# A change to a kernel

A Trainium2 kernel in raw Bass. Each change is traced through the code before it is run; then its result is given, and at the end why.

## The inputs

From the reference program:

~~~python
D_MODEL = 2048
BATCH = 1
SEQ = 256
DEPTH = 1
HEAD_DIM = 64
Q_BLOCK = 128
RMS_EPS = 1e-6
MASK_VALUE = -1e30
ALIBI_MAX_EXP = 8.0
FOX_HEADS = 7
NSA_HEADS = 8
NSA_KV_GROUPS = 2
NSA_CMP_LEN = 32
NSA_CMP_STRIDE = 16
NSA_SEL_BLOCK = 64
NSA_TOP_N = 16
NSA_WINDOW = 512
NSA_FORCE_SCORE = 1e4
DIL_CONFIGS = ((128, 1), (512, 4), (2048, 16))
DIL_HEADS_PER_GROUP = 3
DIL_HEADS = DIL_HEADS_PER_GROUP * len(DIL_CONFIGS)
DIFF_HEADS = 4
DIFF_QK_DIM = 64
DIFF_V_DIM = 2 * DIFF_QK_DIM
MIX_WIDTH = (FOX_HEADS + NSA_HEADS + DIL_HEADS) * HEAD_DIM + DIFF_HEADS * DIFF_V_DIM
D_FF = ((8 * D_MODEL + 3 * 256 - 1) // (3 * 256)) * 256
NSA_KV = NSA_KV_GROUPS * HEAD_DIM
N_IN = sum(w for _, w in IN_SPLITS)
CHUNK = 64
N_MEM = 256
NORM_EPS = 1e-6
NEG_INF = -1e30
A_HEADS = 8
A_HEAD_DIM = 128
A_WIDTH = A_HEADS * A_HEAD_DIM
A_LEFT_CHUNKS = 8
A_BAND = (A_LEFT_CHUNKS + 1) * CHUNK
REL_CLIP = 128
B_HEADS = 16
B_HEAD_DIM = 64
B_WIDTH = B_HEADS * B_HEAD_DIM
DECAY_LORA = 64
def setup_inputs(seed=0):
    out = dict(first_inputs(seed))
    for name, value in second_inputs(seed + 1).items():
        if name != "x":
            out[name + "_2"] = value
    return out
def setup_inputs(seed=0):
    import zlib
    import numpy as np
    out = dict(_drawn_inputs(seed))
    spreads = {}
    factors = {'norm_mix_g': 8.0,
     'norm_ffn_g': 7.757,
     'fox_f_bias': 3.138,
     'nsa_cmp_pos': 6.67,
     'diff_lambda': 3.861,
     'diff_subln_g': 8.0,
     'a_q_g_2': 8.0,
     'a_k_g_2': 8.0,
     'b_mu_w_2': 64.0,
     'b_k_k_2': 64.0,
     'b_k_a_2': 11.862,
     'b_ln_b_2': 22.434,
     'mem_norm_g_2': 8.0,
     'c_q_g_2': 8.0,
     'c_k_g_2': 8.0,
     'a_rel_bias_2': 8.0,
     'b_w2_2': 5.679,
     'b_ln_w_2': 4.788}
    for name, (base, spread) in spreads.items():
        noise = np.random.default_rng([zlib.crc32(name.encode()), seed]).standard_normal(out[name].shape)
        drawn = base * np.exp(spread * noise) if base else spread * noise
        out[name] = jnp.asarray(drawn.astype(out[name].dtype))
    for name, factor in factors.items():
        out[name] = (out[name] * factor).astype(out[name].dtype)
    return out
~~~

## The kernel

This version passes the check below. Parts that the changes do not touch are left out, as marked.

~~~python
import concourse.bass as bass
from concourse import mybir
from contextlib import ExitStack
import numpy as np
P = 128
SEQ = 256
TT = SEQ // P
D = 2048
KT = D // P
DH = 64
FOX, NSA, DIL, DIFF = 7, 8, 9, 4
N_CMP = 15
# ... lines 13 to 15 left out
CH = 512
LOAD = KT * CH
# ... lines 18 to 25 left out
N_ADA, N_EARLY, N_MID = 24, 8, 12
PLAN = {}
def plan_loads():
    at = 0
# ... lines 30 to 38 left out
    at = 0
# ... lines 40 to 47 left out
VEC = {}
N_VEC = place(VEC, ("c", 16), ("ada_b", 96), ("norm_mix", 16), ("norm_ffn", 16), ("norm_2", 16), ("mem_norm", 16),
# ... lines 50 to 52 left out
PAIRS = ([("fd", t, FD_Q + t, FD_K + t) for t in range(8)] + [("slc", t, NSA_Q + t, SLCK) for t in range(4)]
# ... lines 54 to 60 left out
UNIT_ORDER = [(qt, p) for qt, g in GROUP_SEQ for p in GROUPS[g]]
N_ATT = len(UNIT_ORDER)
# ... lines 63 to 127 left out
        first, first_low = (at_mm[v, 0], at_mm[v, 8]) if v < end else (len(order) - 1, len(order) - 1)
        for half in range(2):
# ... lines 130 to 139 left out
HOSTED = 4 * N_DENSE
HOSTED_LOADS = W_IN_ORDER[N_DENSE:]
HOSTED_UNITS = [(i, q, 4) for i in range(4) for q in range(4)] + [(4 + nb, q, 2) for nb in range(4) for q in range(2)]
# ... lines 143 to 145 left out
def plan_hosted():
# ... lines 147 to 164 left out
        first, first_low = (at_mm[v, 0], at_mm[v, 8]) if v < LAST_HOSTED else (N_STEPS - 1, N_STEPS - 1)
        for half in range(2):
# ... lines 167 to 169 left out
    for k, (i, q, of) in enumerate(HOSTED_UNITS):
        if q == of - 1:
            for m in range(TT):
                evict[min(at_mm[HOSTED + k, 12 * m + 11] + m, N_STEPS - 1)].append((i, m, HOSTED + k))
    return parts, high, low, evict
HOSTED_PE, HOSTED_HIGH, HOSTED_LOW, HOSTED_EVICT = plan_hosted()
# ... lines 176 to 185 stand in the diff
        n = 2 * t + j
        return N_ALIBI + N_DIL if n < FOX else N_ALIBI + n - FOX
    if kind == "diff":
# ... lines 189 to 196 left out
def constants():
# ... lines 198 to 216 left out
    end = np.arange(N_CMP) * CMP_STRIDE + CMP_LEN - 1
    dc = (np.arange(SEQ)[:, None] - end[None]).astype(np.float32)
# ... lines 219 to 226 stand in the diff
def rows(v):
    return np.broadcast_to(v.reshape(1, -1), (P, v.size))
# ... lines 229 to 232 left out
    at, r = 0, {}
# ... lines 234 to 251 left out
    def __init__(self, engine, semaphore, start=0):
        self.engine, self.semaphore, self.n = engine, semaphore, start
# ... lines 254 to 259 left out
def hybrid_blocks(nc, A, out):
    ctx = ExitStack()
    with ctx:
# ... lines 263 to 268 left out
        Wb = sb("weights", 2, LOAD)
        xT = sb("xT", KT, SEQ)
        h = sb("h", TT, D)
        xn = sb("xn", TT, D)
        arena = sb("arena", 22000)
        cst = sb("cst", N_CONST)
# ... lines 275 to 289 stand in the diff
        ident, ones, tri = const("ident"), const("ones"), const("tri")
        used_misc = [0]
        def small(n):
            a = used_misc[0]
# ... lines 294 to 300 stand in the diff
        at = 12288 + N_TAB * TAB_W
        cmp_tabs = arena[:, at:at + 8 * TT * N_CMP].rearrange("p (h m c) -> p h m c", h=8, m=TT)
# ... lines 303 to 310 stand in the diff
        vec = sb("vec", 16 + 96 + 64 + FOX + 256 + 128 + 64 + 128)
        def v_(name):
            a, n = VEC[name]
            return vec[:, a:a + n]
        g_row = arena[:, 14336:14336 + D]
        xT_flat = xT[:].rearrange("p k s -> p (k s)")
        g_row2, diag2 = xT_flat[:, 2048:4096], xT_flat[:, 0:2048].rearrange("p (k n) -> p k n", n=P)
        g_tmp2 = xn[:].rearrange("p m n -> p (m n)")[:, 0:1024].rearrange("p (m n) -> p m n", m=TT)
        g_tmp = arena[:, 16384:16384 + 1024].rearrange("p (m n) -> p m n", m=TT)
        diag = arena[:, 18432:18432 + 2048].rearrange("p (k n) -> p k n", n=P)
        def parts(name, byte, *shape):
            return nc.alloc_sbuf_tensor_at(name, [P, *shape], F32R, offset=byte)
        FFN_U, DOWN_U = unit_of(PLAN["ffn"][0]), unit_of(PLAN["down"][0])
        DOWN_K = KF // 4
        LO_A = 40
        h_hi = parts("h_high", at_byte["arena"], KF, SEQ)
        h_lo_a = parts("h_low_a", at_byte["arena"] + 4 * KF * SEQ, LO_A, SEQ)
# ... lines 328 to 332 left out
        def ada_piece(i):
            if i < 72:
                at = arena[:, 12288 + i % 3 * 1024:12288 + (i % 3 + 1) * 1024]
            elif i < 88:
                at = arena[:, (0, 1024, 4096)[i % 3]:(1024, 2048, 5120)[i % 3]]
            elif i < 8 * N_MID:
# ... lines 339 to 350 stand in the diff
        sums = small(2 * NPAIR * TT).rearrange("p (m i) -> p m i", m=TT)
# ... lines 352 to 368 left out
        ada_tmp = sb("ada_tmp", CH)
# ... lines 370 to 372 left out
        crow = arena[0:FOX, 20480:20480 + SEQ]
        ccol = fz
        fox_tabs = xn[:, 0, 1024:2048].rearrange("p (b j k) -> p b j k", b=2, j=2)
# ... lines 376 to 384 stand in the diff
            "lam_in", "lam_exp", "o_ready", "subln_ready", "diff_in", "g_diag", "g_sum", "g_row_ready",
# ... lines 386 to 394 left out
        s_ = S
        block = ctx.enter_context(nc.Block())
        def early_of(n):
            return (early2 if n % 2 else early), 2 * (n % 2), n // 2
# ... lines 399 to 402 left out
        SB, OBS1 = 2, (5, 7)
# ... lines 404 to 408 left out
        def tokens(at, n=W3):
# ... lines 410 to 499 left out
        def pool_block2(pool):
# ... lines 501 to 503 left out
            repeated(early_row, "final_g", 0, D).then_inc(s_["row_early"], 16)
# ... lines 505 to 507 left out
            repeated(final_row, "final_g", 0, D).then_inc(s_["final_in"], 16)
            pool.wait_ge(s_["mem_saved"], 16)
            pool.dma_start(arena[:, R0:R0 + TT * D], mem_dram).then_inc(s_["mem_in"], 16)
            pool.dma_start(vec[:, 176:176 + 512], A["vec2"][:, 0:512]).then_inc(s_["gain_in"], 16)
            pool.dma_start(ada_tmp[:, 0:256], A["vec2"][:, 512:768]).then_inc(s_["gain_in"], 16)
            pool.dma_start(mu_wa, A["vec2"][:, 768:769], allow_slow_non_contiguous=True).then_inc(s_["gain_in"], 16)
            pool.wait_ge(s_["x1_ready"], 2)
            pool.dma_start(x1_dram, HF).then_inc(s_["x1_saved"], 16)
            pool.dma_start(a_bias.rearrange("p h w -> p (h w)"), A["a_bias"]).then_inc(s_["bias_in"], 16)
            pool.wait_ge(s_["pv_read"], G0 + A_UNITS[-1][0] + 1)
            pool.dma_start(row_slot[3], A["w2a2"]).then_inc(s_["row_in3"], 16)
            for slot, i in ((4, 3), (0, 0), (1, 1), (2, 2)):
                repeated(row_slot[slot], "b_rows", i).then_inc(s_[f"row_in{slot}"], 16)
            pool.dma_start(b_cst, A["b_cst"]).then_inc(s_["bcst_in"], 16)
# ... lines 522 to 543 left out
            for r in CHUNKS:
                pool.dma_start(b_masks[r, 0:10 * DH].rearrange("p (l n) -> p l n", n=DH),
                               A["masks"][r].rearrange("p (l n) -> p l n", n=P)[:, :, r]).then_inc(s_["masks_in"], 16)
                a0 = CONST["ident"][0]
                pool.dma_start(ident2[r], A["const"][r, a0:a0 + P][:, r]).then_inc(s_["masks_in"], 16)
# ... lines 549 to 576 left out
        def act_block2(act, copy, final_squares, rounds, high, split_transposes, woven):
# ... lines 578 to 584 left out
            def read_c_q(i):
                act.wait_ge(s_["unit_done"], unit_of(PLAN["c_q"][0] + i, 3) + 1)
                copy(c_q[:, :, i * CH:(i + 1) * CH], psum[:, 2 * (i % 2):2 * (i % 2) + 2]).then_inc(s_["acc_free"], 1)
# ... lines 588 to 1568 left out
        def _(sp):
            sp.dma_start(vec[:], A["vec"][:, 0:vec.shape[1]]).then_inc(s_["vec_in"], 16)
            sp.dma_start(mem_x[:, 1], A["mem"][P:SEQ]).then_inc(s_["mem_in1"], 16)
            sp.dma_start(cst[:], A["const"]).then_inc(s_["const_in"], 16)
            for u in range(16):
# ... lines 1574 to 1577 left out
                if u == RING:
                    sp.dma_start(h[:], A["x"].rearrange("(m p) n -> p m n", p=P)).then_inc(s_["x_in"], 16)
# ... lines 1580 to 1597 left out
        def _(pool):
            pool.dma_start(mem_x[:, 0], A["mem"][0:P]).then_inc(s_["mem_in"], 16)
            for n in range(N_EARLY):
                buf, which, _ = early_of(n)
# ... lines 1602 to 1613 stand in the diff
            pool.wait_ge(s_["early_used"], 2 * N_EARLY)
            for i in range(3):
                piece(i)
# ... lines 1617 to 1622 stand in the diff
                    nc.gpsimd.dma_start(cmp_w1[half * DH:half * DH + DH], A["cmp_w1"]).then_inc(s_["w1_in"], 16)
                if i >= 20 and i % 6 == 2 and i <= 44:
                    c0, c1 = cuts[(i - 20) // 6], cuts[(i - 20) // 6 + 1]
                    nc.gpsimd.dma_start(arena[:, 12288 + c0:12288 + c1], A["tabs"][:, c0:c1]).then_inc(s_["tabs_in0"], 16)
                if i == 74:
                    pool.wait_ge(s_["piece_used"], 72)
                    nc.gpsimd.dma_start(arena[:, 12288:12288 + a], A["tabs"][:, 0:a]).then_inc(s_["tabs_in1"], 16)
                if i == 72:
                    pool.wait_ge(s_["scored"], 16)
                if i == 88:
                    pool.wait_ge(s_["piece_used"], 86)
                    pool.wait_ge(s_["unit_done"], HOSTED + 4 * len(HOSTED_LOADS))
                elif i >= 8 * N_MID:
                    pool.wait_ge(s_["piece_used"], i)
# ... lines 1637 to 1642 stand in the diff
        @block.scalar
        def _(act):
            step = Steps(act, s_["act_step"])
            rounds = [0]
            def copy(out_, in_, scale=1.0):
                return nc.scalar.activation(out_, in_, ACT.Copy, scale=scale)
# ... lines 1649 to 1671 left out
            def high(g):
# ... lines 1673 to 1675 left out
                copy(unit_hi[:, g % 2], ring[:, g % RING]).then_inc(s_["unit_high"], 1)
# ... lines 1677 to 1723 left out
            act.wait_ge(s_["const_in"], 16)
            for i in range(2):
# ... lines 1726 to 1731 stand in the diff
            act.wait_ge(s_["mem_in1"], 16)
            square_sums(mem_x, 0)
            read_transposes(KT, v_("mem_norm"), dst=memT)
            def read_mem(i):
                act.wait_ge(s_["mem_done"], 4 * i + 4)
                copy(mem_out[:, :, i * CH:(i + 1) * CH], psum[:, 2 * (i % 2):2 * (i % 2) + 2])\
                    .then_inc(s_["acc_free"], 1)
            read_mem(0)
# ... lines 1740 to 1750 stand in the diff
            for q in range(2, 4):
                split_transposes(KT // 4, z_hi, scale_col, mod[:, 0:16], first=q * 4)
                high(q)
            def projected(pos):
                i = W_IN_ORDER[pos]
                act.wait_ge(s_["unit_done"], 4 * pos + 4)
# ... lines 1757 to 1761 left out
                if i == 8:
                    act.wait_ge(s_["mem_saved"], 16)
                copy(tm[:, :, (i - 8) * CH:(i - 7) * CH], src).then_inc(s_["acc_free"], 1)
            for pos in range(N_DENSE):
                for q in range(4):
# ... lines 1767 to 1770 left out
                    if (pos, q) == (2, 3):
                        act.wait_ge(s_["acc_free"], acc + 4)
                        nc.scalar.activation(gate[:], tm[:, :, V_GATE:V_GATE + 24], ACT.Tanh, scale=0.5)\
                          .then_inc(s_["gate_exp"], 1)
# ... lines 1775 to 1779 left out
                    if (pos, q) == (3, 1):
                        act.wait_ge(s_["f_abs"], 1)
                        nc.scalar.activation(fe[:], fe[:], ACT.Exp).then_inc(s_["f_ln"], 1)
                        act.wait_ge(s_["f_ln"], 1)
                        nc.scalar.activation(fe[:], fe[:], ACT.Ln, bias=1.0).then_inc(s_["f_ln"], 1)
# ... lines 1785 to 1787 left out
                    if (pos, q) == (5, 0):
                        act.wait_ge(s_["crow_sum"], 1)
                        copy(crow, psum[0:FOX, TRB, 0:SEQ], scale=-1.0).then_inc(s_["crow_ready"], 1)
# ... lines 1791 to 1793 left out
                        copy(kcT[:], psum[:, OB, 0:N_CMP]).then_inc(s_["kc_ready"], 1)
# ... lines 1795 to 1807 left out
            def read_probT(n):
                nk = keys(n)
                act.wait_ge(s_["pt_sum"], n + 1)
# ... lines 1811 to 1814 left out
                copy(probT(n)[0:rows_, :, 0:w],
                     psum[0:rows_, TRB].rearrange("p (j k) -> p j k", j=2)[:, :, 0:w]).then_inc(s_["pt_ready"], 1)
# ... lines 1817 to 1819 left out
            def hosted_high(g, half):
# ... lines 1821 to 1824 left out
                copy(unit_hi[:, g % 2, c], ring[:, g % RING, c]).then_inc(s_["unit_high" if half else "hosted_half"], 1)
            def hosted_read(i, m, g):
# ... lines 1827 to 1832 left out
                if load is None:
                    act.wait_ge(s_["piece_used"], 88)
                    copy(fd_part[i - len(HOSTED_LOADS)][:, m], src).then_inc(s_["hosted_free"], 1)
                elif load >= 8:
                    w = W_IN_USED if load == 11 else CH
                    copy(tm[:, m, (load - 8) * CH:(load - 8) * CH + w], src[:, 0:w]).then_inc(s_["hosted_free"], 1)
# ... lines 1839 to 1841 left out
            def bank_round(r, bank):
                rounds[0] += 1
                act.wait_ge(s_["tr_ready"], rounds[0])
                copy(z_hi[:, 2 * r:2 * r + 2], psum[:, bank].rearrange("p (k s) -> p k s", k=2)).then_inc(s_["z_split"], 1)
# ... lines 1846 to 1868 left out
            def read_g_row(n):
                act.wait_ge(s_["g_sum"], n + 1)
                copy(g_row2 if n else g_row, psum[:, 4:8].rearrange("p b n -> p (b n)")).then_inc(s_["g_row_ready"], 1)
# ... lines 1872 to 1877 left out
                high(FFN_U + q)
# ... lines 1879 to 1885 stand in the diff
                i, u = divmod(v, 8)
# ... lines 1887 to 1902 left out
        def _(pe):
# ... lines 1904 to 1916 left out
            mm = nc.tensor.matmul
# ... lines 1918 to 1957 left out
            def split_product(name, first=0, count=None):
                base, n = PLAN[name]
                for i in range(first, first + (n - first if count is None else count)):
# ... lines 1961 to 1979 stand in the diff
            def mem_unit(u):
# ... lines 1981 to 1985 left out
                for m in range(TT):
                    for k in range(4):
                        ins = mm(psum[:, 2 * (i % 2) + m], memT[:, 4 * q + k, m * P:(m + 1) * P], w[:, k],
                                 start=(q == 0 and k == 0), stop=(q == 3 and k == 3), skip_group_check=True)
                ins.then_inc(s_["mem_done"], 1)
            def x_ready(c):
                if c == 0:
# ... lines 1993 to 2007 stand in the diff
                for v in range(2):
                    for l in range(CMP_LEN):
                        for g in range(2):
                            r = slice(g * DH, g * DH + DH)
# ... lines 2012 to 2017 left out
            for pos in range(1, N_DENSE):
                pe.wait_ge(s_["acc_free"], acc + pos + 1)
                for q in range(4):
                    if W_IN_ORDER[pos] < 8:
# ... lines 2022 to 2030 stand in the diff
                        pe.wait_ge(s_["logf_ready"], 1)
                        row = psum[0:FOX, TRB]
                        nc.tensor.matmul(row[:, 0:P], logf[:, 0], tri, start=True, stop=True)
                        nc.tensor.matmul(row[:, P:SEQ], logf[:, 0], ones, start=True, stop=False)
                        nc.tensor.matmul(row[:, P:SEQ], logf[:, 1], tri, start=False, stop=True)
                        col = psum[:, TRB, SEQ:SEQ + TT * FOX].rearrange("p (m i) -> p m i", m=TT)
                        nc.tensor.matmul(col[:, 0], tri, logf[:, 0], start=True, stop=True)
                        nc.tensor.matmul(col[:, 1], ones, logf[:, 0], start=True, stop=False)
                        nc.tensor.matmul(col[:, 1], tri, logf[:, 1], start=False, stop=True).then_inc(s_["crow_sum"], 1)
# ... lines 2040 to 2048 left out
            def scores(n):
                qt, p = UNIT_ORDER[n]
                kind, t, q, k = PAIRS[p]
                nk = keys(n)
                if n:
# ... lines 2054 to 2061 stand in the diff
                    pe.wait_ge(s_["kc_ready"], 2)
                if (qt, p) == (0, GROUPS[5][0]):
                    pe.wait_ge(s_["hosted_free"], 8)
                qs = slice(qt * P, qt * P + P)
# ... lines 2066 to 2077 left out
            def transpose_probs(n):
# ... lines 2079 to 2089 left out
                ins.then_inc(s_["pt_sum"], 1)
            def values(n):
                qt, p = UNIT_ORDER[n]
                kind, t, _, _ = PAIRS[p]
# ... lines 2094 to 2097 left out
                if p == GROUPS[g][0]:
                    if G >= 2:
# ... lines 2100 to 2107 stand in the diff
                    pe.wait_ge(s_["hosted_free"], 4)
                for j in range(2):
                    i = 2 * (p - GROUPS[g][0]) + j
                    if kind == "cmp":
# ... lines 2112 to 2120 left out
            def hosted(n):
                for g, a, b in HOSTED_PE[n]:
                    i, q, of = HOSTED_UNITS[g - HOSTED]
# ... lines 2124 to 2168 left out
            for n in range(N_STEPS):
# ... lines 2170 to 2180 left out
                if n == N_ATT + 2:
                    pe.wait_ge(s_["o_ready"], 2)
                    pe.wait_ge(s_["pt_ready"], N_ATT)
                    pe.wait_ge(s_["pv_read"], len(GROUP_SEQ) - 1)
# ... lines 2185 to 2201 stand in the diff
            pe.wait_ge(s_["hosted_free"], 2 * (len(HOSTED_LOADS) + 4))
            w_out_unit(1, True, False)
# ... lines 2204 to 2214 left out
            for v in range(END1 - FFN_U):
                i, u = divmod(v, 8)
                g = FFN_U + v
                if i < 11:
                    if u % 4 == 0:
                        pe.wait_ge(s_["acc_free"], acc + 2 * i + u // 4 + 1)
                    if v == 0:
                        pe.wait_ge(s_["g_row_ready"], 1)
# ... lines 2223 to 2237 stand in the diff
                    pe.wait_ge(s_["acc_free"], acc + 2 * i + 2)
                    transposes(gu, 4)
            pe_block2(pe, mm, transposes, unit, split_product, woven, first_load, rounds)
        @block.vector
        def _(dve):
            step = Steps(dve, s_["dve_step"])
# ... lines 2244 to 2251 left out
            def scale_columns(src, by):
                for c in range(4):
                    for m in range(TT):
                        cs = slice(c * CH, (c + 1) * CH)
                        V.tensor_scalar(xn[:, m, cs], src[:, m, cs], by[:, m:m + 1], None, ALU.mult)\
                            .then_inc(s_["norm_ready"], 1)
            def scale_tokens(src):
                for m in range(TT):
                    V.tensor_scalar(xn[:, m], src[:, m], rstd[:, m:m + 1], None, ALU.mult)\
                        .then_inc(s_["norm_ready"], 1)
# ... lines 2262 to 2288 left out
                                    ALU.subtract).then_inc(s_["tr_free"], 1)
            def low(g):
# ... lines 2291 to 2348 stand in the diff
                                            lam[:, i:i + 1]))
            step.wait()
            V.tensor_copy(lam[:, 3:4], lam[:, 0:1]).then_inc(s_["lam_in"], 1)
# ... lines 2352 to 2370 stand in the diff
            dve.wait_ge(s_["lam_exp"], 1)
# ... lines 2372 to 2375 left out
            def fox_logits():
                dve.wait_ge(s_["acc_free"], acc + 4)
                a = VEC["fox_b"][0]
                step(V.tensor_tensor(fz[:], tm[:, :, V_FOXF:V_FOXF + FOX],
                                     vec[:, a:a + FOX].unsqueeze(1).broadcast_to([P, TT, FOX]), ALU.add)); step.wait()
                V.scalar_tensor_tensor(fe[:], fz[:], -1.0, fz[:], ALU.mult, ALU.min).then_inc(s_["f_abs"], 1)
            def fox_logs():
                dve.wait_ge(s_["f_ln"], 2)
                step(V.tensor_scalar(fz[:], fz[:], 0.0, None, ALU.min)); step.wait()
                V.tensor_tensor(logf[:], fz[:], fe[:], ALU.subtract).then_inc(s_["logf_ready"], 1)
                dve.wait_ge(s_["gate_exp"], 1)
                step(V.tensor_scalar(gate[:], gate[:], 0.5, 0.5, ALU.mult, ALU.add))
            def blocks():
                dve.wait_ge(s_["acc_free"], acc + 3)
                pos = v_("cmp_pos").rearrange("p (v l) -> p v l", v=2)
# ... lines 2391 to 2403 left out
            def gelu_out():
# ... lines 2405 to 2424 stand in the diff
                nk = keys(n)
                if kind != "fd" or 2 * t >= FOX:
# ... lines 2427 to 2432 left out
            def score(n):
                qt, p = UNIT_ORDER[n]
                kind, t, _, _ = PAIRS[p]
                nk = keys(n)
                dve.wait_ge(s_["scores"], n + 1)
                if n >= 2:
                    dve.wait_ge(s_["pt_sum"], n - 1)
                elif n == 0:
                    dve.wait_ge(s_["tabs_in0"], 80)
                if (qt, p) == (0, GROUPS[2][0]):
                    dve.wait_ge(s_["tabs_in1"], 16)
                for j in range(2):
# ... lines 2445 to 2448 left out
                    else:
                        i = table_of(kind, t, j)
                        tab = tabs[:, i, 0:P] if qt == 0 else tabs[:, i, P:P + nk]
# ... lines 2452 to 2459 stand in the diff
            def bank_of(G):
                return psum[:, OBS1[G % 2]]
            def items(x, w):
                return x.rearrange("p (i d) -> p i d", d=w)
# ... lines 2464 to 2471 left out
            def finish(G):
# ... lines 2473 to 2512 left out
                V.tensor_tensor(items(ada_tmp, 2 * DH), items(bank_of(G), 2 * DH),
                                f.unsqueeze(2).broadcast_to([P, 4, 2 * DH]), ALU.mult).then_inc(s_["pv_read"], 1)
# ... lines 2515 to 2553 left out
            for n in range(N_ATT + 4):
# ... lines 2555 to 2573 left out
                if n == N_ATT + 2:
                    split_transposes(KT // 4, z_hi, z_lo, first=12)
                if n in MID_PIECE:
# ... lines 2577 to 2583 stand in the diff
                V.tensor_tensor(diag2 if n else diag[:], ident.unsqueeze(1).broadcast_to([P, KT, P]),
                                mod[:, col:col + KT].unsqueeze(2).broadcast_to([P, KT, P]), ALU.mult)\
# ... lines 2586 to 2610 left out
            def first_half_residual(nb):
                c = slice(nb * CH, nb * CH + CH)
                tmp = fd_part[nb]
                step(V.tensor_tensor(tmp, tmp, g_row[:, c].unsqueeze(1).broadcast_to([P, TT, CH]), ALU.mult)); step.wait()
# ... lines 2615 to 2644 left out
            V.tensor_scalar(stat[:], stat[:], 1.0 / D, EPS, ALU.mult, ALU.add).then_inc(s_["root_ready"], 1)
# ... lines 2646 to 2678 left out
            for v in range(END1 - FFN_U):
# ... lines 2680 to 2682 left out
                if 1 <= i <= 11 and u == 1:
# ... lines 2684 to 2686 left out
                    V.tensor_tensor(gu, silu_g.rearrange("p (m n) -> p m n", m=TT), psum[:, 2:4], ALU.mult)\
# ... lines 2688 to 2699 stand in the diff
                if nb > 0 and k == 1:
# ... lines 2701 to 2704 left out
def layout(inputs):
# ... lines 2706 to 2708 left out
    def put(name, w, first=0):
# ... lines 2710 to 2712 left out
    early = ada[:N_EARLY].reshape(N_EARLY, P, 2, LOAD // 2).transpose(0, 2, 1, 3)
# ... lines 2714 to 2727 left out
    vec = np.zeros((P, N_VEC), np.float32)
    def vput(name, a):
        at, n = VEC[name]
# ... lines 2731 to 2757 left out
    at = PLAN["ups"][0]
# ... lines 2759 to 2782 left out
def kernel(**inputs):
# ... lines 2784 to 2787 left out
    A = {k: nc.dram_tensor(f"in_{k}", v.shape, F32, kind="ExternalInput").ap() for k, v in arrays.items()}
# ... lines 2789 to 2792 left out
~~~

## The check

Each version is built for the chip and then run in the instruction-level simulator with its race detector on. The run must end, and the outputs must be finite and agree with the reference within bounds. A version can fail by a data race, a semaphore race, a deadlock, NaN or inf, wrong values, a read of memory that it has not written, or a refusal by the build. The simulator fills memory that was never written with NaN and refuses most reads of bytes that still belong to an earlier tile. The race detector takes semaphore waits and drains, with what follows from them, as order. Queue order serves between TensorE's matmuls and transposes, except in the row-tile case below; on another engine it does not order a compute instruction's write after an earlier compute instruction's read, whatever the distance. It also counts as data races, when nothing orders them, two engines on one PSUM bank and 32-partition quadrant, reads included; two matmuls from different row tiles of one tiling mode into one bank and quadrant; and two Pool instructions in which different Q7 cores both read or both write the same 16 partitions, the cores being counted from each operand's start partition. A wait on an engine's compute instruction covers its earlier compute instructions. Most reads of SBUF or PSUM bytes last written under another tensor's name are refused, padding included.

## Change 1, to the kernel above

~~~diff
--- before.py
+++ after.py
@@ -176,10 +176,6 @@
 SLOT_PIECE = [range(k * 56 // 27, (k + 1) * 56 // 27) for k in range(27)] + [range(0)]
 MID_AT = ([*range(0, 8)] + [*range(9, 17)] + [*range(18, 26)] + [*range(27, 35)] + [*range(36, 44)])
 MID_PIECE = {n: 56 + k for k, n in enumerate(MID_AT)}
-ADA_END = [next(k for k in range(28) if 8 * m + 7 in SLOT_PIECE[k]) for m in range(7)]
-ADA_SUM_SLOT = {min(k + 2, 27): N_EARLY + m for m, k in enumerate(ADA_END)}
-ADA_READ_SLOT = {min(k + 4, 27): N_EARLY + m for m, k in enumerate(ADA_END[:-1])}
-MID_SUM = {n + 2: N_EARLY + i // 8 for n, i in MID_PIECE.items() if i % 8 == 7}
 FD_ROUNDS = (26, 27, 28, 29)
 def table_of(kind, t, j):
     if kind == "fd":
@@ -219,8 +215,13 @@
     cmp = np.stack([np.where(dc >= 0, -np.float32(2.0 ** (-(i + 1))) * dc, NEG) for i in range(8)])
     cmp = cmp.reshape(8, TT, P, N_CMP).transpose(2, 0, 1, 3).reshape(P, -1)
     return c, np.concatenate([t.reshape(P, -1), cmp], 1).astype(np.float32)
+def by_outputs(w):
+    k, n = w.shape
+    return w.T.reshape(n // CH, CH // P, P, k).transpose(0, 2, 1, 3).reshape(n // CH, P, -1)
 def tiles(w):
     k, n = w.shape
+    if n == 6 * D:
+        return by_outputs(w)
     return w.reshape(k // P, P, n // CH, CH).transpose(2, 1, 0, 3).reshape(n // CH, P, -1)
 def cols(v):
     return v.reshape(-1, P).T
@@ -275,15 +276,7 @@
         misc = sb("misc", 870)
         psum = ctx.enter_context(nc.psum_tensor("psum", [P, 8, CH], F32))
         ACC, TRB, OB = 0, 4, 6
-        def ada_buf(i):
-            if i < 15 and i % 2 or i >= N_EARLY + N_MID:
-                return ada_tmp[:]
-            return ada_acc
-        def ada_bank(i):
-            if N_EARLY <= i < N_EARLY + N_MID:
-                return TRB + 1 if i < 15 else SB
-            return OB
-        early2 = Wb[:, 1].rearrange("p (k n) -> p k n", n=CH)
+        early2 = Wb[:, 1].rearrange("p (b k) -> p b k", k=D)
         def const(name):
             a, n = CONST[name]
             return cst[:, a:a + n]
@@ -294,7 +287,7 @@
             used_misc[0] += n
             assert used_misc[0] <= 870, used_misc[0]
             return misc[:, a:a + n]
-        early = arena[:, 12288:12288 + LOAD].rearrange("p (k n) -> p k n", n=CH)
+        early = arena[:, 12288:12288 + LOAD].rearrange("p (b k) -> p b k", k=D)
         qk = arena[:, 0:8192].rearrange("p (t s) -> p t s", s=SEQ)
         tm = arena[:, 8192:12288].rearrange("p (m n) -> p m n", m=TT)
         tabs = arena[:, 12288:12288 + N_TAB * TAB_W].rearrange("p (t w) -> p t w", w=TAB_W)
@@ -303,8 +296,6 @@
         at += 8 * TT * N_CMP
         blk = arena[:, 12288 + LOAD:12288 + LOAD + 2 * CMP_LEN * N_CMP].rearrange("p (v l c) -> p v l c", v=2, l=CMP_LEN)
         at += 2048
-        ada_acc = arena[:, at:at + CH]
-        at += CH
         assert at <= 22000, at
         cmp_w1 = xn[:].rearrange("p m n -> p (m n)").rearrange("p (v l e) -> p v l e", v=2, l=CMP_LEN)
         o = xn
@@ -339,12 +330,14 @@
                 at = (xT_flat[:, 3072:4096], Wb[:, 1, 3 * UNIT:3 * UNIT + 1024], Wb[:, 1, 3 * UNIT + 1024:4 * UNIT])[i % 3]
             else:
                 at = xn_flat[:, 2048:3072]
-            return at.rearrange("p (k n) -> p k n", n=CH)
+            return at
+        c_start, c_diag = xT_flat[:, 0:D], xT_flat[:, D:2 * D].rearrange("p (k n) -> p k n", n=P)
+        c_dram = nc.dram_tensor("c_kept", (P, D), F32, kind="Internal").ap()
+        def c_row(i):
+            return h[:, 0] if i < 8 * N_MID else arena[:, 19456:19456 + D]
         N_PIECES = 8 * (N_ADA - N_EARLY)
         N_LATE = N_PIECES - 8 * N_MID
-        PIECE_AT = {4 + i * 82 // N_LATE: 8 * N_MID + i for i in range(N_LATE)}
-        ADA_SUM_AT = {v + 1: N_EARLY + i // 8 for v, i in PIECE_AT.items() if i % 8 == 7}
-        ADA_READ_AT = {v + 2: N_EARLY + i // 8 for v, i in PIECE_AT.items() if i % 8 == 7}
+        PIECE_AT = {4 + i * 68 // N_LATE: 8 * N_MID + i for i in range(N_LATE)}
         R_FFN = 4 * (KT // 2)
         c_act, mod, scale_col = small(16), small(96), small(16)
         stat, rstd = small(2), small(2)
@@ -376,9 +369,10 @@
         fd_part = [arena[:, at:at + 1024].rearrange("p (m n) -> p m n", m=TT) for at in (0, 1024, 4096, 5120)]
         S = {n: sem(n) for n in (
             "x_in", "vec_in", "const_in", "mem_unit0", "mem_unit1", "mem_unit2", "mem_unit3", "mem_done", "mem_in1", "acc_free",
-            "dve_step", "act_step", "ada_step", "ada_sum", "mod_ready",
+            "dve_step", "act_step", "mod_ready",
+            "c_row", "c_kept", "x_back",
             "c_exp", "stat_ready", "root_ready", "norm_ready", "tr_ready", "tr_free",
-            "tabs_in0", "tabs_in1", "w1_in", "ada_in0", "ada_in1", "ada_in2", "ada_in3", "early_used", "mem_saved", "piece_used", "gate_exp", "gate_done", "f_abs", "f_ln", "logf_ready",
+            "tabs_in0", "tabs_in1", "w1_in", "ada_in0", "ada_in1", "ada_in2", "ada_in3", "early_used", "mem_saved", "piece_used", "gate_exp", "f_abs", "f_ln", "logf_ready",
             "crow_sum", "crow_ready",
             "blk_ready", "cmp_hidden", "cmp_exp_in", "cmp_exp", "gelu_ready", "cmp_out", "kc_ready",
             "scores", "scored", "exps", "pt_sum", "pt_ready", "pv", "pv_read", "dil_in", "dil_exp",
@@ -1602,12 +1596,12 @@
                 for half in range(2):
                     if n >= 2:
                         pool.wait_ge(s_["early_used"], 2 * (n - 2) + half + 1)
-                    k = slice(half * KT // 2, (half + 1) * KT // 2)
-                    pool.dma_start(buf[:, k], A["ada_early"][n, half].rearrange("p (k n) -> p k n", n=CH))\
+                    k = slice(2 * half, 2 * half + 2)
+                    pool.dma_start(buf[:, k], A["ada_early"][n, half].rearrange("p (b k) -> p b k", k=D))\
                         .then_inc(s_[f"ada_in{which + half}"], 16)
             def piece(i):
                 src = A["loads"][PLAN["ada_b"][0] + i // 8][:, (i % 8) * 2 * CH:(i % 8 + 1) * 2 * CH]
-                pool.dma_start(ada_piece(i), src.rearrange("p (k n) -> p k n", n=CH)).then_inc(s_[f"ada_in{i % 3}"], 16)
+                pool.dma_start(ada_piece(i), src).then_inc(s_[f"ada_in{i % 3}"], 16)
             n_tabs = A["tabs"].shape[1]
             a = N_ALIBI * TAB_W
             cuts = [a + i * TAB_W * 2 for i in range(5)] + [n_tabs]
@@ -1617,6 +1611,8 @@
             pool.wait_ge(s_["acc_free"], FIRST_ACC["mem"] + 4 + 2)
             pool.dma_start(mem_dram, arena[:, 8192:8192 + TT * D]).then_inc(s_["mem_saved"], 16)
             pool.wait_ge(s_["tr_ready"], 16)
+            pool.wait_ge(s_["c_row"], 4)
+            pool.dma_start(c_dram, h[:, 0]).then_inc(s_["c_kept"], 16)
             for i in range(3, N_PIECES):
                 if i in (3, 5):
                     half = (i - 3) // 2
@@ -1637,6 +1633,10 @@
                 else:
                     pool.wait_ge(s_["piece_used"], i - 2)
                 if i == 8 * N_MID:
+                    pool.wait_ge(s_["c_kept"], 16)
+                    pool.dma_start(h[:, 0], A["x"][0:P]).then_inc(s_["x_back"], 16)
+                    pool.wait_ge(s_["pt_sum"], N_ATT)
+                    pool.dma_start(arena[:, 19456:19456 + D], c_dram).then_inc(s_["c_kept"], 16)
                     pool.wait_ge(s_["tr_ready"], R_FFN)
                 piece(i)
             pool_block2(pool)
@@ -1726,6 +1726,8 @@
                 copy(small0[:, i:i + 1], cst[:, 0:1]).then_inc(s_["acc_free"], 1)
             act.wait_ge(s_["vec_in"], 16)
             nc.scalar.activation(c_act[:], v_("c"), ACT.Tanh, scale=0.5).then_inc(s_["c_exp"], 1)
+            act.wait_ge(s_["c_row"], 2)
+            copy(c_start, psum[:, 0:4].rearrange("p b n -> p (b n)")).then_inc(s_["c_row"], 1)
             act.wait_ge(s_["lam_in"], 1)
             nc.scalar.activation(lam[:, 0:2], lam[:, 0:2], ACT.Exp).then_inc(s_["lam_exp"], 1)
             act.wait_ge(s_["mem_in"], 16)
@@ -1740,11 +1742,14 @@
             act.wait_ge(s_["x_in"], 16)
             square_sums(h, 1)
             read_mem(1)
+            act.wait_ge(s_["norm_ready"], 4)
+            copy(h[:, 0], c_start).then_inc(s_["c_row"], 1)
             read_mem(2)
             base, acc = PLAN["w_in"][0], FIRST_ACC["w_in"]
             act.wait_ge(s_["early_used"], 2 * N_EARLY)
             high(0)
-            act.wait_ge(s_["mod_ready"], N_EARLY + 1)
+            act.wait_ge(s_["mod_ready"], 1)
+            act.wait_ge(s_["c_row"], 4)
             split_transposes(KT // 2, z_hi, scale_col, mod[:, 0:16])
             high(1)
             read_mem(3)
@@ -1879,7 +1884,7 @@
             mixer_squares(3)
             act.wait_ge(s_["root_ready"], 5)
             nc.scalar.activation(rstd[:], stat[:], ACT.Sqrt).then_inc(s_["root_ready"], 1)
-            act.wait_ge(s_["mod_ready"], 22)
+            act.wait_ge(s_["mod_ready"], 2)
             woven(FFN_U, z_hi, scale_col, mod[:, 48:64])
             acc = FIRST_ACC["ffn"]
             for v in range(END1 - FFN_U):
@@ -1961,19 +1966,14 @@
                     pe.wait_ge(s_["acc_free"], FIRST_ACC[name] + i + 1)
                     for q in range(4):
                         unit(unit_of(base + i, q), 4 * q, 2 * (i % 2), q == 0, q == 3, z_hi, z_lo)
-            def ada_sum(i):
-                if i < N_EARLY:
-                    pe.wait_ge(s_["early_used"], 2 * i + 2)
-                    if i:
-                        pe.wait_ge(s_["mod_ready"], i + (i > 8))
-                else:
-                    pe.wait_ge(s_["piece_used"], 8 * (i - N_EARLY + 1))
-                    pe.wait_ge(s_["mod_ready"], i + 1 + (i >= N_EARLY + N_MID))
-                for j in range(4):
-                    ins = nc.tensor.matmul(psum[:, ada_bank(i), 508 + j:509 + j] if ada_bank(i) == SB else psum[:, ada_bank(i), j:j + 1],
-                                           ada_buf(i)[:, j * P:(j + 1) * P], ones[:, 0:1], start=True, stop=True)
-                ins.then_inc(s_["ada_sum"], 1)
+            def row_of(diagonals, bank):
+                for b in range(4):
+                    ins = mm(psum[:, bank + b], ones, diagonals[:, 4 * b:4 * b + 4].rearrange("p k n -> p (k n)"),
+                             start=True, stop=True)
+                return ins
             pe.wait_ge(s_["const_in"], 16)
+            pe.wait_ge(s_["c_row"], 1)
+            row_of(c_diag, 0).then_inc(s_["c_row"], 1)
             pe.wait_ge(s_["norm_ready"], 2)
             transposes(xn, KT)
             pe.wait_ge(s_["tr_free"], rounds[0])
@@ -1993,15 +1993,13 @@
                     pe.wait_ge(s_["norm_ready"], 4)
                     pe.wait_ge(s_["tr_free"], KT // 2)
             for u in range(16):
-                if u == 15:
-                    ada_sum(N_EARLY - 1)
+                if u == 0:
+                    pe.wait_ge(s_["c_row"], 3)
                 if u >= 14:
                     if u == 14:
                         x_ready(0)
                         transposes(xn, KT // 4)
                 mem_unit(u)
-                if u % 2 == 0 and 2 <= u <= 14:
-                    ada_sum(u // 2 - 1)
             def cmp_hidden():
                 pe.wait_ge(s_["w1_in"], 32)
                 pe.wait_ge(s_["blk_ready"], 4)
@@ -2022,9 +2020,6 @@
                         unit_features(4 * pos + q, 4 * q, 2 * (pos % 2), q == 0, q == 3)
                     else:
                         unit(4 * pos + q, 4 * q, 2 * (pos % 2), q == 0, q == 3, z_hi, z_lo)
-                    slot = 4 * (pos - 1) + q
-                    if slot in ADA_SUM_SLOT:
-                        ada_sum(ADA_SUM_SLOT[slot])
                     if (pos, q) == (2, 1):
                         cmp_hidden()
                     if (pos, q) == (4, 1):
@@ -2054,8 +2049,6 @@
                     pe.wait_ge(s_["scored"], n)
                 else:
                     pe.wait_ge(s_["acc_free"], acc + N_DENSE + 2)
-                if n in MID_SUM:
-                    ada_sum(MID_SUM[n])
                 if p == GROUPS[0][0]:
                     pe.wait_ge(s_["crow_ready"], 2)
                 if kind == "cmp":
@@ -2100,8 +2093,6 @@
                         pe.wait_ge(s_["pv_read"], G - 1)
                     elif G == 1:
                         pe.wait_ge(s_["kc_ready"], 2)
-                    else:
-                        pe.wait_ge(s_["mod_ready"], 16)
                 if (qt, p) == (0, 3):
                     pe.wait_ge(s_["hosted_free"], 2)
                 if (qt, p) == (0, GROUPS[5][0]):
@@ -2185,17 +2176,12 @@
                     transposes(o, KT // 4, 12)
             def g_rows(n):
                 pe.wait_ge(s_["g_diag"], n + 1)
-                for b in range(4):
-                    of = diag2 if n else diag
-                    ins = nc.tensor.matmul(psum[:, 4 + b], ones, of[:, 4 * b:4 * b + 4].rearrange("p k n -> p (k n)"),
-                                           start=True, stop=True)
-                ins.then_inc(s_["g_sum"], 1)
+                row_of(diag2 if n else diag, 4).then_inc(s_["g_sum"], 1)
             def w_out_unit(k, first, last):
                 nb, q = W_OUT_ORDER[len(W_OUT_ORDER) - 8 + k]
                 unit(LAST_HOSTED + k, 4 * q, W_OUT_BANK[nb], first, last, z_hi, z_lo)
             pe.wait_ge(s_["scored"], N_ATT)
             pe.wait_ge(s_["tr_free"], rounds[0])
-            pe.wait_ge(s_["mod_ready"], N_EARLY + N_MID + 1)
             w_out_unit(0, True, False)
             pe.wait_ge(s_["o_ready"], 3)
             transposes(o, KT // 4, 8)
@@ -2223,15 +2209,12 @@
                         woven(xn, lambda c: pe.wait_ge(s_["norm_ready"], 4 + 2 * c + 2), g, first_load)
                     elif v >= 4:
                         unit(g, 4 * (u % 4), 2 * (u // 4), u % 4 == 0, u % 4 == 3, z_hi, z_lo)
-                    if v in ADA_SUM_AT:
-                        ada_sum(ADA_SUM_AT[v])
                 else:
                     nb, k = divmod(g - DOWN_U, DOWN_K)
                     if k == 0:
                         pe.wait_ge(s_["acc_free"], FIRST_ACC["down"] + nb + 1)
                     if nb == 0 and k == 7:
                         pe.wait_ge(s_["tr_free"], rounds[0])
-                        pe.wait_ge(s_["mod_ready"], 26)
                         g_rows(1)
                     unit(g, 0, 2 * (nb % 2), k == 0, k == DOWN_K - 1, h_hi[:, 4 * k:4 * k + 4], h_low(4 * k))
                 if 1 <= i <= 11 and u == 2:
@@ -2291,58 +2274,31 @@
                 dve.wait_ge(s_["unit_high"], g + 1)
                 V.tensor_tensor(ring_lo[:, g % RING], ring[:, g % RING], unit_hi[:, g % 2].bitcast(F32), ALU.subtract)\
                     .then_inc(s_["unit_low"], 1)
-            ada_n, ada_steps = [0], [0]
-            def ada_part(k0, k1):
-                n_early = ada_n[0]
-                early, which, nth = early_of(n_early)
-                for k in range(k0, k1):
-                    if k % (KT // 2) == 0:
-                        dve.wait_ge(s_[f"ada_in{which + k // (KT // 2)}"], 16 * (nth + 1))
-                    acc_ = ada_buf(n_early)
-                    if k == 0:
-                        if n_early >= 2:
-                            dve.wait_ge(s_["ada_sum"], n_early - 1)
-                        ins = V.tensor_scalar(acc_, early[:, 0], c_act[:, 0:1], None, ALU.mult)
-                    else:
-                        if k == KT // 2:
-                            dve.wait_ge(s_["early_used"], 2 * n_early + 1)
-                        else:
-                            dve.wait_ge(s_["ada_step"], ada_steps[0])
-                        ins = V.scalar_tensor_tensor(acc_, early[:, k], c_act[:, k:k + 1], acc_, ALU.mult, ALU.add)
-                    if (k + 1) % (KT // 2) == 0:
+            bias_at = VEC["ada_b"][0]
+            def ada_early(n):
+                buf, which, nth = early_of(n)
+                for b in range(4):
+                    if b % 2 == 0:
+                        dve.wait_ge(s_[f"ada_in{which + b // 2}"], 16 * (nth + 1))
+                    col = 4 * n + b
+                    ins = V.tensor_tensor_reduce(buf[:, b], buf[:, b], c_start, 1.0, vec[:, bias_at + col:bias_at + col + 1],
+                                                 ALU.mult, ALU.add, mod[:, col:col + 1])
+                    if b % 2:
                         ins.then_inc(s_["early_used"], 1)
-                    else:
-                        ins.then_inc(s_["ada_step"], 1)
-                        ada_steps[0] += 1
-                ada_n[0] += k1 == KT
             def ada_pieces(i):
-                n = N_EARLY + i // 8
                 dve.wait_ge(s_[f"ada_in{i % 3}"], 16 * (N_EARLY // 2 + i // 3 + 1))
-                for j in range(2):
-                    k = 2 * (i % 8) + j
-                    acc_ = ada_buf(n)
-                    if k == 0:
-                        dve.wait_ge(s_["ada_sum"], n if n >= 15 else n - 1)
-                        ins = V.tensor_scalar(acc_, ada_piece(i)[:, 0], c_act[:, 0:1], None, ALU.mult)
-                    else:
-                        if j:
-                            dve.wait_ge(s_["ada_step"], ada_steps[0])
-                        else:
-                            dve.wait_ge(s_["piece_used"], i)
-                        ins = V.scalar_tensor_tensor(acc_, ada_piece(i)[:, j], c_act[:, k:k + 1], acc_, ALU.mult, ALU.add)
-                    if j:
-                        ins.then_inc(s_["piece_used"], 1)
-                    else:
-                        ins.then_inc(s_["ada_step"], 1)
-                        ada_steps[0] += 1
-            def ada_read(i):
-                dve.wait_ge(s_["ada_sum"], i + 1)
-                a = VEC["ada_b"][0]
-                V.tensor_tensor(mod[:, 4 * i:4 * i + 4], psum[:, SB, 508:512] if ada_bank(i) == SB else psum[:, ada_bank(i), 0:4], vec[:, a + 4 * i:a + 4 * i + 4],
-                                ALU.add).then_inc(s_["mod_ready"], 1)
+                half, col = i % 2, 4 * N_EARLY + i // 2
+                if half:
+                    dve.wait_ge(s_["piece_used"], i)
+                first = mod[:, col:col + 1] if half else vec[:, bias_at + col:bias_at + col + 1]
+                V.tensor_tensor_reduce(ada_piece(i), ada_piece(i), c_row(i)[:, half * 1024:(half + 1) * 1024], 1.0, first,
+                                       ALU.mult, ALU.add, mod[:, col:col + 1]).then_inc(s_["piece_used"], 1)
             dve.wait_ge(s_["c_exp"], 1)
             step(V.tensor_scalar(c_act[:], c_act[:], 0.5, 0.5, ALU.mult, ALU.add)); step.wait()
             step(V.tensor_tensor(c_act[:], c_act[:], v_("c"), ALU.mult)); step.wait()
+            dve.wait_ge(s_["const_in"], 16)
+            V.tensor_tensor(c_diag, ident.unsqueeze(1).broadcast_to([P, KT, P]),
+                            c_act[:].unsqueeze(2).broadcast_to([P, KT, P]), ALU.mult).then_inc(s_["c_row"], 1)
             lv = v_("lam").rearrange("p (i d) -> p i d", i=4)
             for i in range(2):
                 step(V.tensor_tensor_reduce(lv[:, 2 * i], lv[:, 2 * i], lv[:, 2 * i + 1], 1.0, 0.0, ALU.mult, ALU.add,
@@ -2352,19 +2308,16 @@
             V.tensor_scalar(v_("subln"), v_("subln"), 1.0 - LAM_INIT, None, ALU.mult).then_inc(s_["subln_ready"], 1)
             rms(0)
             scale_tokens(mem_x)
+            dve.wait_ge(s_["c_row"], 3)
             for i in range(N_EARLY):
-                ada_part(0, KT)
-                if i:
-                    ada_read(i - 1)
+                ada_early(i)
                 if i == 4:
                     rms(1)
                     scale_tokens(h)
-            ada_read(N_EARLY - 1)
-            dve.wait_ge(s_["mod_ready"], N_EARLY)
+            dve.wait_ge(s_["early_used"], 2 * N_EARLY)
             V.scalar_tensor_tensor(scale_col[:], mod[:, 16:32], 1.0, v_("norm_mix"), ALU.add, ALU.mult)\
                 .then_inc(s_["mod_ready"], 1)
-            dve.wait_ge(s_["mod_ready"], 9)
-            dve.wait_ge(s_["early_used"], 2 * N_EARLY)
+            dve.wait_ge(s_["mod_ready"], 1)
             for q in range(4):
                 split_affine(mod[:, 0:16], 4 * q)
                 low(q)
@@ -2405,20 +2358,18 @@
                 dve.wait_ge(s_["cmp_exp"], 1)
                 step(V.tensor_scalar(z[4], z[3], 0.5, 0.5, ALU.mult, ALU.add)); step.wait()
                 V.tensor_tensor(z[5], z[4], z[0], ALU.mult).then_inc(s_["gelu_ready"], 1)
+            dve.wait_ge(s_["c_row"], 4)
             beside = {(1, 3): blocks, (2, 3): fox_logits, (3, 1): gelu_in, (3, 3): fox_logs, (4, 0): gelu_out}
             for pos in range(1, N_DENSE):
                 for q in range(4):
                     slot = 4 * (pos - 1) + q
                     low(4 * pos + q)
-                    if slot in ADA_READ_SLOT:
-                        ada_read(ADA_READ_SLOT[slot])
                     if (pos, q) in beside:
                         beside[pos, q]()
                     for i in SLOT_PIECE[slot]:
                         ada_pieces(i)
             low(HOSTED)
             low(HOSTED + 1)
-            ada_read(N_EARLY + 6)
             def fox_table(n):
                 qt, p = UNIT_ORDER[n]
                 kind, t, _, _ = PAIRS[p]
@@ -2452,8 +2403,6 @@
                     step(V.tensor_tensor_reduce(prob[:, n % 2, j, 0:nk], psum[:, SB + j, 0:nk], tab,
                                                 1.0, -3.0e38, ALU.add, ALU.max,
                                                 nmax[:, qt, 2 * p + j:2 * p + j + 1]))
-                if n in MID_SUM:
-                    ada_read(MID_SUM[n])
                 step.wait()
                 V.tensor_scalar(nmax[:, qt, 2 * p:2 * p + 2], nmax[:, qt, 2 * p:2 * p + 2], -1.0, None, ALU.mult)\
                     .then_inc(s_["scored"], 1)
@@ -2577,7 +2526,8 @@
                     ada_pieces(MID_PIECE[n])
                 if n + 1 < N_ATT:
                     fox_table(n + 1)
-            dve.wait_ge(s_["mod_ready"], 21)
+            dve.wait_ge(s_["piece_used"], 8 * N_MID)
+            dve.wait_ge(s_["x_back"], 16)
             V.scalar_tensor_tensor(scale_col[:], mod[:, 64:80], 1.0, v_("norm_ffn"), ALU.add, ALU.mult)\
                 .then_inc(s_["mod_ready"], 1)
             def g_diag(n, col):
@@ -2688,12 +2638,13 @@
                         .then_inc(s_["acc_free"], 1)
                 if 1 <= i <= 11 and u == 5:
                     split_transposes(4, h_hi[:, 4 * (i - 1):4 * i], h_low(4 * (i - 1)))
+                if v == 4:
+                    dve.wait_ge(s_["c_kept"], 32)
                 if v in PIECE_AT:
                     ada_pieces(PIECE_AT[v])
-                if v in ADA_READ_AT:
-                    ada_read(ADA_READ_AT[v])
+                if v == max(PIECE_AT) + 1:
+                    dve.wait_ge(s_["piece_used"], N_PIECES)
                 if v == DOWN_U - FFN_U + 2:
-                    dve.wait_ge(s_["mod_ready"], 26)
                     dve.wait_ge(s_["unit_done"], DOWN_U)
                     g_diag(1, 80)
                 nb, k = divmod(FFN_U + v - DOWN_U, DOWN_K)
~~~

### Trace

1. Hunks in order.
- The `ADA_*` and `MID_SUM` tables go. `by_outputs` lays the ada weights out by output column.
- `ada_buf`, `ada_bank` and `ada_acc` go. `early` and `early2` are viewed as 4 rows of 2048.
- `ada_piece` becomes flat, 1024 wide. `c_start` and `c_diag` are added in `xT`, `c_dram` in DRAM. `c_row(i)` is `h[:, 0]` for i < 96, else `arena[:, 19456:21504]`. `PIECE_AT` uses 68.
- Semaphores `c_row`, `c_kept` and `x_back` are added; `ada_step`, `ada_sum` and `gate_done` go.
- Pool saves c, reloads x into `h[:, 0]`, and loads c into the arena.
- Act copies c to `c_start`, then to `h[:, 0]`. `mod_ready` targets become 1 and 2.
- PE drops `ada_sum`, gains `row_of`, and loses several `mod_ready` waits.
- DVE uses `tensor_tensor_reduce` into `mod`, builds `c_diag`, and has new waits on `c_row`, `piece_used`, `x_back` and `c_kept`.

2. Layout. `w.T.reshape(24, 4, 128, 2048).transpose(0, 2, 1, 3)` puts w[k, 512n+128b+p] at partition p, offset 2048b+k. Early load n writes mod column `4 * n + b`, which is output 128(4n+b)+p, matching `cols`. For pieces, i = 0 gives column 32, half 0. i = 55 gives load 14, b = 3, half 1, column 32+27 = 59. i = 127 gives column 95, half 1. The indices agree.

3. Row of c. `c_diag` (c_row 1) goes through `row_of(c_diag, 0)` into banks 0 to 3 (c_row 2), then Act copies it to `c_start` (c_row 3). Column 128k+n receives c_act[n, k], the right order. Could `mem_unit(0)` overwrite banks 0 to 3 before the copy? `if u == 0: pe.wait_ge(s_["c_row"], 3)` stands before it.

4. `h[:, 0]`. Act writes it after `norm_ready` 4, two counts from `scale_tokens(mem_x)` and two from `scale_tokens(h)`, so x has been consumed. Pool's save waits for c_row 4. The x reload happens at i = 96 after `piece_used` 96 and `c_kept` 16, so both the last DVE reader and the save are finished. DVE then waits for `x_back` 16. The residual use is after that wait.

5. `c_start` overwritten? It lies in `xT`, and Act's copy to `h[:, 0]` reads it. Act waits for c_row 4 before its own split. DVE waits for c_row 4 only after the four `split_affine` calls. Whether those calls write `xT`, or wait for an Act split first, is in left-out lines. No verdict rests on this.

6. Operands. `tensor_tensor_reduce` takes SBUF inputs and a `[P, 1]` start value instead of 0.0. The Trainium skill's VectorE page allows a scalar operand that is either an immediate or `[P, 1]`; whether the builder accepts it in this argument is not shown by a printed line. Read-after-write on `mod[:, col]` between halves is covered by `dve.wait_ge(s_["piece_used"], i)` for odd i. Early results are covered by `early_used` 16 before `scale_col` reads them.

7. Piece buffers are now written in place by DVE. Piece i reuses the slot of i-3, and Pool waits for `piece_used` i-2, which covers that write. From i = 96 the single `xn_flat` slot waits for `piece_used` i.

8. Removed PE waits. `mod_ready` 16 stood before the first `values`, whose bank is 5. The deleted sums used banks 5, 2 and 6. The first probabilities need `scored` from DVE, later in its stream than the dense work, so that dependency supplies the order. `mod_ready` 21 before `w_out_unit(0)` guarded columns 508 to 511 of bank 2, now unused; `scored` N_ATT remains. `mod_ready` 26 before `g_rows(1)` is replaced by `g_diag` 2 behind DVE's `piece_used` 128.

9. Late c row in the arena, 19456 to 21504. When does the FFN product reach it? `h_low` starts at word 44*256 = 11264, so word 19456 is its chunk 32, written at i = 9, u = 5, v = 77. The last piece is at v = 4 + 31*68//32 = 69, and at v = 70 DVE waits for `piece_used` 128. This overlap closes. `crow` at 20480 is read by attention scores, and Pool's `pt_sum` N_ATT follows all of them.

10. What else lives in those words? The unchanged line `diag = arena[:, 18432:18432 + 2048]` covers 18432 to 20480. The new DMA writes 19456 to 21504. The overlap is 19456 to 20480, which is 1024 words per partition, the upper half of `diag` (k = 8 to 15).

11. Who uses `diag`, and when? `g_diag(0, ...)` writes it on DVE. The function is defined after the loop over `range(N_ATT + 4)`, so its call is later. On PE, `g_rows` is likewise defined after the step loop; for n = 0, `row_of(diag2 if n else diag, 4)` reads all 16 blocks. PE waits for `g_row_ready` 1 at v = 0, so this happens before the FFN.

12. What orders the DMA with those accesses? Pool at i = 96 runs `pool.wait_ge(s_["pt_sum"], N_ATT)` and then `pool.dma_start(arena[:, 19456:19456 + D], c_dram)`. `pt_sum` N_ATT comes from the last `transpose_probs`, before `g_rows(0)` on PE. It therefore does not cover the PE read. The wait for `tr_ready` R_FFN is printed after the DMA and cannot hold it back.

13. Could DVE or PE instead wait until the DMA has landed? `c_kept` is a new name, so all its waits are in the diff: Pool's 16 for the save, and DVE's `c_kept` 32 at `v == 4`, inside the FFN loop. The DVE write of `diag` and its PE read come before that. `x_back` 16 concerns the earlier DMA into `h[:, 0]`; the arena DMA is issued afterwards with its own completion. Per the Trainium skill's DMA page, only the full completion count shows that data has landed, and nobody waits for this count before using `diag`.

14. Consequence. The DMA write is unordered with both the DVE write and the PE read of the same 1024 words. If the DMA lands first, `diag` destroys half of c and the late mod columns are wrong; if it lands between write and read, the gate row is wrong. The detector reports the missing order in either case.

15. Weighing. The overlap at `arena[:, 19456:20480]` follows from printed addresses and waits and does not depend on timing. The open points in steps 5 and 6 rest on unseen lines or builder behaviour and rank below it. Resulting value errors would come after the race report. The forecast is a data race between Pool's reload of c and the `diag` accesses.

Verdict before the run: it fails with a data race (chance of passing: 5 in 100).

### Result

The version failed with a data race.

~~~text
RaceCondition: Single-core race (core 0)
WRITE(arena) without proper synchronization with prior op WRITE(arena) that updates c_kept to 32, but this WRITE only waited on c_kept >= 16. The prior op is SDMA packets on SWDGE queue 0 (qPoolDynamic) engines 0,1,2,3,4,5,6,7,8,9,10,11,12,13,14,15 (#124 on engine 0).
Prior Instruction I-1073 :  PL DMACopy wait:S[pt_sum]>=48 out=[dt.float32@arena_set+19456:[[22000, 128], [1, 2048]]] in=[dt.float32@c_kept_set:[[2048, 128], [1, 2048]]] queue=qPoolDynamic mode=Copy oob_is_err=True cce_op=AluOpType.bypass single_packet=False ant_dge_precooked=False  update:S[c_kept]+=16
Current Instruction I-18843 : DVE TensorTensor out=[dt.float32@arena_set+18432:[[22000, 128], [1, 2048]]] in=[dt.float32@cst_set:[[386, 128], [0, 16], [1, 128]], dt.float32@misc_set+48:[[870, 128], [1, 16], [0, 128]]] op=AluOpType.mult  update:S[g_diag]++1
~~~

## Trying a fix

Steps 10 to 14 found this fault: I-1073, Pool's reload at `arena_set+19456` after `pt_sum` 48, is unordered with I-18843, DVE's `diag` write at 18432. The reload must follow PE's `diag` read, which `g_sum` 1 signals; DVE's later `c_kept` 32 wait can stay.

~~~diff
--- before.py
+++ after.py
@@ -1636,5 +1636,5 @@
                     pool.wait_ge(s_["c_kept"], 16)
                     pool.dma_start(h[:, 0], A["x"][0:P]).then_inc(s_["x_back"], 16)
-                    pool.wait_ge(s_["pt_sum"], N_ATT)
+                    pool.wait_ge(s_["g_sum"], 1)
                     pool.dma_start(arena[:, 19456:19456 + D], c_dram).then_inc(s_["c_kept"], 16)
                     pool.wait_ge(s_["tr_ready"], R_FFN)
~~~

`g_sum` 1 follows DVE's `diag` write through `g_diag`, and PE's reads and all `transpose_probs` before it. `x_back` is issued before the new wait, so DVE can still reach `g_diag(0)`. PE sends `g_sum` before the FFN transposes that Pool needs anyway, so a deadlock is unlikely. The risk left is a second fault in the late pieces or in left-out users of those words, which the race hid. A pass is more likely than not. Chance of passing: 77 in 100.

The patched version passed the check.

The patched version passed the check, though it was not run on a chip. The patch cures the fault: the reload follows PE's `diag` read and still follows `pt_sum`. The forecast's "before the FFN transposes that Pool needs anyway" rests on left-out counts. If they hold, moving the reload below the `R_FFN` wait likely also serves.

## Why change 1 failed

The deciding rule is the check's own: a semaphore wait orders only what the awaited count covers, with what follows from it. Of the two DMAs that raise `c_kept`, DVE's `x_back` 16 implies only the save of c, so it gives no order with the reload. Before the change, Pool had no reload into the arena at 19456, so `diag` needed no order against one.

A chip would be exposed too, as step 14 shows; the reload is harmless only after the PE read.

The trace in hindsight. The forecast was right. Steps 10 to 13 decided it: the shared words, a `pt_sum` wait that precedes the use of `diag`, and a full count awaited only at `v == 4`. The message names the two writes; the PE read in step 12 is not named. Recounts hold: 44*256 = 11264, chunk 32 at v = 77, last piece at v = 69. Step 5 rested on left-out lines, and step 11's call sites were inferred from where the functions are defined. The patched version settles both open doubts, of steps 5 and 6, for the simulator: it keeps the `xT` views and the `[P, 1]` start value in `tensor_tensor_reduce`.

To carry over. When a change parks new data in a shared arena, list every fixed view over those words, including unchanged ones, and check that each use of such a view is ordered before the DMA is issued or after the last use of the new data, or lies in other words. Waiting for the DMA's full count protects a reader of the new data, but a later write through an old view would still destroy that data while it is needed.
